# A change to a kernel

A Trainium2 kernel in raw Bass. Each change is traced through the code before it is run; then its result is given, and at the end why.

## The inputs

From the reference program:

~~~python
D_MODEL = 2048
BATCH = 1
SEQ = 512
DEPTH = 1
N_MIXERS = 4
N_SWA = (DEPTH + 3) // N_MIXERS
N_RWKV = (DEPTH + 2) // N_MIXERS
N_MLSTM = (DEPTH + 1) // N_MIXERS
N_FOX = DEPTH // N_MIXERS
SWA_HEAD_DIM = 64
SWA_HEADS = D_MODEL // SWA_HEAD_DIM
SWA_KV_HEADS = SWA_HEADS // 8
SWA_GROUP = SWA_HEADS // SWA_KV_HEADS
SWA_WIDTH = SWA_HEADS * SWA_HEAD_DIM
SWA_KV_WIDTH = SWA_KV_HEADS * SWA_HEAD_DIM
SWA_IN = 2 * SWA_WIDTH + 2 * SWA_KV_WIDTH
SWA_WINDOW = 128
SWA_BLOCK = 128
REL_BUCKETS = 32
REL_MAX_DIST = 128
RWKV_HEAD_DIM = 64
RWKV_HEADS = D_MODEL // RWKV_HEAD_DIM
RWKV_DECAY_LORA = 96
RWKV_AAA_LORA = 96
RWKV_N_MIX = 6
MLSTM_HEADS = 8
MLSTM_V_DIM = D_MODEL // MLSTM_HEADS
MLSTM_QK_DIM = MLSTM_V_DIM // 2
MLSTM_QK_WIDTH = MLSTM_HEADS * MLSTM_QK_DIM
MLSTM_V_WIDTH = MLSTM_HEADS * MLSTM_V_DIM
MLSTM_IN = 2 * MLSTM_QK_WIDTH + 3 * MLSTM_V_WIDTH + 2 * MLSTM_HEADS
MLSTM_CHUNK = 128
FOX_HEAD_DIM = 64
FOX_HEADS = D_MODEL // FOX_HEAD_DIM
FOX_BLOCK = 128
def setup_inputs(seed=0):
    out = dict(first_inputs(seed))
    for name, value in second_inputs(seed + 1).items():
        if name != "x":
            out[name + "_2"] = value
    return out
def setup_inputs(seed=0):
    import zlib
    import numpy as np
    out = dict(_drawn_inputs(seed))
    spreads = {}
    factors = {'swa_norm': 4.499,
     'swa_q_gain': 8.0,
     'swa_k_gain': 8.0,
     'swa_sinks': 8.0,
     'norm_w_2': 3.905,
     'q_norm_w_2': 8.0,
     'k_norm_w_2': 7.46,
     'lambda_q1_2': 4.056,
     'lambda_k1_2': 2.952,
     'subln_w_2': 8.0}
    for name, (base, spread) in spreads.items():
        noise = np.random.default_rng([zlib.crc32(name.encode()), seed]).standard_normal(out[name].shape)
        drawn = base * np.exp(spread * noise) if base else spread * noise
        out[name] = __import__('jax').numpy.asarray(drawn.astype(out[name].dtype))
    for name, factor in factors.items():
        out[name] = (out[name] * factor).astype(out[name].dtype)
    return out
~~~

## The kernel

This version passes the check below. Parts that the changes do not touch are left out, as marked.

~~~python
import math
from contextlib import ExitStack
import numpy as np
import concourse.bass as bass
from concourse import mybir
P = 128
TOK = 512
META = 16
ALL = META + TOK
D = 2048
KC = D // P
NB = TOK // P
QTR = KC // 4
POINTS = 8
HEADS, KV, HD = 32, 4, 64
SWA_K = HEADS * HD
SWA_V = SWA_K + KV * HD
SWA_GATE = SWA_V + KV * HD
UNITS = 4
BUCKETS, MAX_DIST = 32, 128
# ... lines 21 to 27 left out
MASKED = -1e30
F32, F32R, BF16 = mybir.dt.float32, mybir.dt.float32r, mybir.dt.bfloat16
ALU, ACT = mybir.AluOpType, mybir.ActivationFunctionType
AX_X = mybir.AxisListType.X
TILES2 = [("dfq", 4096, (0,), False), ("dfk", 5120, (1, 2), True), ("dfv", 6144, (3, 0), True),
          ("dfg", 7168, (1,), False), ("sbq", 0, (2,), False), ("sbk", 1024, (3, 0), True),
          ("sbv", 2048, (1, 2), True), ("sbg", 3072, (3,), False)]
# ... lines 35 to 39 left out
def shape_constants():
# ... lines 41 to 46 left out
    before = (k < m).astype(f)
# ... lines 48 to 56 left out
    causal = np.zeros((P, ALL), f)
# ... lines 58 to 69 left out
def build(nc, x, rel_bias, norm1, w_in1, q_gain1, k_gain1, sinks, w_out1, meta, norm2, w_in2, q_gain2, k_gain2,
          lq1, lk1, lq2, lk2, subln, w_out2, c_mats, c_rope, c_causal, c_strict, c_rel, rel_rows, x1, out):
    with ExitStack() as ctx:
        def sb(name, shape, dt=F32, scope=ctx):
            return scope.enter_context(nc.sbuf_tensor(name, shape, dt))
# ... lines 75 to 84 left out
        ident, head_ones, ones, before = (mats[:, i, :] for i in range(4))
        gnorm = sb("gnorm", [P, 2, KC])
        row_eps = sb("row_eps", [P, NB])
        gains = sb("gains", [P, 6])
        ssq = sb("ssq", [P, 2, NB + 1])
        rstd = sb("rstd", [P, 2, NB + 1])
        eps = sb("eps", [P, 2])
        chain_raw = sb("chain_raw", [P, ALL])
        shared = ExitStack()
        qd = sb("qd", [P, 2, TOK], F32R, scope=shared)
        shared.close()
        chain_sq = sb("chain_sq", [P, ALL])
        chain_rs = sb("chain_rs", [P, ALL])
        gate_e = sb("gate_e", [P, TOK])
        shared = ExitStack()
        gate_raw = sb("gate_raw", [P, TOK], scope=shared)
# ... lines 101 to 110 stand in the diff
        relc = sb("relc", [BUCKETS, 2, REL_COLS], scope=rel)
        relb = sb("relb", [HEADS, REL_COLS], scope=rel)
        rel.close()
# ... lines 114 to 130 left out
        one.close()
        two = ctx
        rope = sb("rope", [P, 2, ALL], scope=two)
        causal = sb("causal", [P, ALL], scope=two)
        rs2 = sb("rs2", [P, ALL], scope=two)
# ... lines 136 to 142 stand in the diff
        sbv = sb("sbv", [P, NB, P], scope=two)
        sbvm = sb("sbvm", [META, P], scope=two)
        ssg = sb("ssg", [P, TOK], scope=two)
        att = sb("att", [P, 6, ALL], scope=two)
        work = att[:, 0:2, :]
        prob = att[:, 2:4, :]
        wts = att[:, 4:6, :]
        metar = att[0:META, :, :].rearrange("p a n -> p (a n)")[:, 0:D]
        wmeta = sb("wmeta", [P, NB, META], scope=two)
        shared = ExitStack()
# ... lines 153 to 166 stand in the diff
        kd_m = sb("kd_m", [P, 2, 2, META], F32R, scope=two)
        x1_sq = sbq
        def ps(name, shape):
            return ctx.enter_context(nc.psum_tensor(name, shape, F32))
        G = ps("G", [P, 4, TOK])
        S = ps("S", [P, 2, TOK])
        T = ps("T", [P, TOK])
        O = ps("O", [P, TOK])
# ... lines 175 to 207 left out
        used = {n: sem("used_" + n) for n, *_ in TILES2}
# ... lines 209 to 213 left out
        d_sm, d_smn, d_min, d_s, d_neg, d_exp, d_mid, d_w, d_t, d_pT, d_pv, d_tm, d_ptm, d_pvm = (
# ... lines 215 to 221 left out
        df_hi, df_lo = sem("df_hi"), sem("df_lo")
        def after(eng, s, value):
            if not isinstance(value, int) or value > 0:
                eng.wait_ge(s, value)
# ... lines 226 to 245 left out
        SB_LATER = {7 + 4 * n: n for n in range(NB)}
        SB_A = {6 + 4 * n: n for n in range(NB + 1)}
        SB_PV = {8 + 4 * n: n for n in range(NB + 1)}
# ... lines 249 to 254 stand in the diff
            a = P * (NB - n)
            return P, a, max(a - META, 0)
        def sb_mask(n):
# ... lines 258 to 260 left out
        def _(sp):
            def weights(tile, slot, w_v, col):
                for part, s in enumerate((raw_in[slot], raw_late[slot])):
                    c = slice(part * KC // 2, part * KC // 2 + KC // 2)
                    after(sp, w_lo, 4 * (tile - 2) + 2 * part + 2)
# ... lines 266 to 389 left out
        def _(pe):
# ... lines 391 to 466 left out
            def swa_scores(u, g, j):
                a, width = (0, P) if j == 0 else (P * (j - 1), 2 * P)
# ... lines 469 to 577 left out
            def out2_tile(i, half):
# ... lines 579 to 583 left out
                if first:
                    pe.wait_ge(used["sbk"], N2)
                    pe.wait_ge(used["sbv"], N2)
# ... lines 587 to 606 left out
            def value_rows(two, count, first, rest):
                after(pe, v_raw, count)
                for t in range(NB):
                    pe.transpose(G[:, two[0], P * t:P * t + P], chain_raw[:, first + P * t:first + P * t + P], ident)
                pe.transpose(G[0:META, two[1], 0:P], chain_raw[:, rest:rest + META], ident).then_inc(v_t, 1)
            def finish(h, ti, p):
                name, _, two, _ = TILES2[ti]
                if name in ("dfq", "dfk"):
                    if p == 2:
                        norm_stat(two, 2 * h + ti + 1)
                if name in ("dfv", "sbv") and p == 1:
                    if name == "dfv":
                        value_rows(two, 2 * h + 1, META, 0)
                    else:
# ... lines 621 to 633 stand in the diff
                    j, c = n // 2, n % 2
# ... lines 635 to 642 stand in the diff
                    j = DF_T[m]
                    after(pe, d_w, 4 * h + j + 1)
                    after(pe, d_min, h + 1)
                    after(pe, d_pT, 4 * h + j)
                    for t in range(j + 1):
                        mm = pe.transpose(T[:, P * t:P * t + P], wts[:, j % 2, META + P * t:META + P * t + P], ident)
                    mm.then_inc(d_t, 1)
                if m in DF_PV:
                    j = DF_PV[m]
                    after(pe, d_pT, 4 * h + j + 1)
                    if j == 0:
                        after(pe, used["dfv"], h + 1)
                        after(pe, b_out, h)
                    for t in range(j + 1):
                        mm = pe.matmul(O[:, P * j:P * j + P], dfv[:, t, :], pT2[:, P * t:P * t + P],
                                       start=(j == 0 and t == 0), stop=False, skip_group_check=True)
                    mm.then_inc(d_pv, 1)
                if m == 22:
                    after(pe, d_pT, 4 * h + NB)
                    for j in range(NB):
                        mm = pe.transpose(T[0:META, P * j:P * j + P], wmeta[:, j, :], ident)
# ... lines 664 to 670 stand in the diff
                    pe.matmul(T[:, :], ones, chain_sq[:, 0:TOK], start=True, stop=True).then_inc(d_stat, 1)
            def sb_step(h, m):
                if m in SB_Z:
                    n = SB_Z[m]
                    size, a, q = sb_tile(n)
                    if n == 0:
                        after(pe, used["sbk"], h + 1)
                        after(pe, used["sbq"], h + 1)
# ... lines 679 to 682 left out
                    pe.matmul(S[0:size, n % 2, 0:TOK - q], sbk[:, a:a + size], sbq[:, q:TOK], start=True,
                              stop=False, skip_group_check=True).then_inc(b_z, 1)
                if m in SB_C:
# ... lines 686 to 698 left out
                    for part in (lk_h, lk_l):
                        mm = pe.matmul(z, exact[0:size, 2, 0:size], part[0:size, 0:TOK - q], start=False,
                                       stop=part is lk_l, skip_group_check=True)
                    mm.then_inc(b_c, 1)
                if m in SB_PV:
# ... lines 704 to 706 left out
                    if n == 0:
                        after(pe, used["sbv"], h + 1)
                        after(pe, d_out, h + 1)
                    v = sbv[:, NB - n, :] if n else sbvm[:, :]
                    pe.matmul(O[:, q:TOK], v, prob[0:size, n % 2, 0:TOK - q], start=(n == 0), stop=(n == NB),
                              skip_group_check=True).then_inc(b_pv, 1)
            def head(h, attend):
                for ti, (name, _, two, with_meta) in enumerate(TILES2):
                    for owner, back in OWNERS2[name]:
                        if owner in ("dfq", "dfk"):
# ... lines 717 to 722 stand in the diff
                        if isinstance(h, int) and h == 0 and ti == 0 and p == 6:
                            pe.wait_ge(sq_sum, KC)
                            pe.wait_ge(meta_f, 1)
                            pe.matmul(O[:, :], ones, x1_sq[:, :], start=True, stop=True).then_inc(n2_stat, 1)
# ... lines 727 to 730 left out
                        elif attend:
# ... lines 732 to 747 left out
        def _(act):
# ... lines 749 to 765 left out
            def split(pair, slot, quarter, loaded):
# ... lines 767 to 772 left out
                A(wh[:, slot, q, :], raw[:, slot, q, :], ACT.Copy).then_inc(w_hi, 1)
# ... lines 774 to 778 left out
            def x_hi_of(c):
                act.wait_ge(t_done, c + 1)
                A(xh[:, c, META:ALL], x_bank(c), ACT.Copy, scale=gnorm[:, 0, c:c + 1]).then_inc(x_hi, 1)
# ... lines 782 to 800 left out
            A(rstd[:, 0, 0:NB], ssq[:, 0, 0:NB], ACT.Ln, bias=eps[:, 0:1], scale=1.0 / D).then_inc(rs_done, 1)
# ... lines 802 to 844 left out
            def swa_evict(u, j):
                width = P if j == 0 else 2 * P
# ... lines 847 to 856 left out
            def swa_exp(u, g, j):
                width = P if j == 0 else 2 * P
# ... lines 859 to 865 left out
            def swa_pT(u, j):
                width = 2 * P if j == 0 else 4 * P
# ... lines 868 to 949 left out
            def meta_rstd():
                act.wait_ge(m_ssq, 1)
                r = rstd[0:META, 1, 0:1]
                A(r, ssq[0:META, 1, 2:3], ACT.Ln, bias=eps[0:META, 0:1], scale=1.0 / D).then_inc(m_rs, 1)
                act.wait_ge(m_rs, 1)
                A(r, r, ACT.Exp, scale=-0.5).then_inc(m_rs, 1)
            def second_constants():
                act.wait_ge(lam_mid, 2)
                A(lam[:, 2:4], lam[:, 0:2], ACT.Exp).then_inc(lam_mid, 1)
                for n, m in enumerate((ident, strict[:, 0, :], strict[:, 1, :], strict[:, 2, :])):
                    A(exact[:, n, :], m, ACT.Copy).then_inc(exact_ok, 1)
            def meta_hi_part():
                act.wait_ge(meta_f, 1)
                A(xh[:, :, 0:META], later[:, 0:META * KC].rearrange("p (c m) -> p c m", c=KC), ACT.Copy).then_inc(meta_hi, 1)
# ... lines 964 to 989 left out
            def finish(h, ti, p):
                name, _, two, _ = TILES2[ti]
                if name in ("dfq", "dfk"):
                    count = 2 * h + ti + 1
                    if p == 0:
# ... lines 995 to 997 left out
                        width = ALL if ti else TOK
                        A(chain_sq[:, 0:width], chain_raw[:, 0:width], ACT.Square).then_inc(n_raw, 1)
                    if p == 3:
                        after(act, n_stat, count)
                        for b, (a, e) in zip(two, ((0, TOK),) if ti == 0 else ((0, ALL // 2), (ALL // 2, ALL))):
                            last = A(chain_rs[:, a:e], G[:, b, 0:e - a], ACT.Ln, bias=eps[:, 0:1], scale=1.0 / HD)
                        last.then_inc(n_ln, 1)
                        after(act, n_ln, count)
                        width = TOK if ti == 0 else ALL
                        A(chain_rs[:, 0:width], chain_rs[:, 0:width], ACT.Exp, scale=-0.5).then_inc(n_rs, 1)
                    if p == 5:
                        buf, width = (dfk, ALL) if ti else (dfq, TOK)
                        after(act, n_kn, count)
                        for base in (0, HD):
                            for to, of in ((0, ROT // 2), (ROT // 2, 0)):
                                act.dma_start(chain_rs[base + to:base + to + ROT // 2, 0:width],
                                              buf[base + of:base + of + ROT // 2, 0:width]).then_inc(n_rot, 16)
                if name in ("dfv", "sbv"):
                    n = 1 if name == "dfv" else 2
                    if p == 2:
                        after(act, v_t, 2 * h + n)
                        if name == "dfv":
# ... lines 1020 to 1028 stand in the diff
                    after(act, e_raw, n + 1)
                    A(gate_e[:, :], (dsg if name == "dfg" else ssg)[:, :], ACT.Exp, scale=-1.0).then_inc(e_gate, 1)
                    after(act, e_gate, 3 * n + 1)
                    A(gate_e[:, :], gate_e[:, :], ACT.Ln, bias=1.0).then_inc(e_gate, 1)
                    after(act, e_gate, 3 * n + 2)
                    A(gate_e[:, :], gate_e[:, :], ACT.Exp, scale=-1.0).then_inc(e_gate, 1)
            def df_split(h, p):
                if p == 3:
                    after(act, used["dfq"], h + 1)
                    after(act, used["dfk"], h + 1)
                    for c in range(2):
                        lo, hi = HD * c, HD * c + HD
                        A(qd[lo:hi, c, :], dfq[lo:hi, :], ACT.Copy).then_inc(df_hi, 1)
                if p in (4, 5):
                    after(act, b_c, 5 * h)
# ... lines 1044 to 1050 stand in the diff
                        lo, hi = HD * c, HD * c + HD
                        for to in (lo, HD - lo):
                            A(kd_m[to:to + HD, c, 0, :], dfk[lo:hi, 0:META], ACT.Copy).then_inc(df_hi, 1)
            def df_step(h, m):
                if m in DF_EXP:
                    n = DF_EXP[m]
                    j = n // 2
                    width = META + P * (j + 1)
                    after(act, d_neg, 8 * h + n + 1)
                    after(act, d_w, 4 * h + j)
                    if n < 2:
                        after(act, b_pv, 5 * h)
                    A(prob[:, n % 2, 0:width], work[:, n % 2, 0:width], ACT.Exp, bias=st2[:, 1, n:n + 1], scale=-1.0,
                      accum_out=st2[:, 2, n:n + 1]).then_inc(d_exp, 1)
                if m in DF_PT:
                    j = DF_PT[m]
                    after(act, d_t, 4 * h + j + 1)
                    after(act, d_pv, 4 * h + j)
                    if j == 0:
                        after(act, d_pvm, h)
                    A(pT2[:, 0:P * (j + 1)], T[:, 0:P * (j + 1)], ACT.Copy).then_inc(d_pT, 1)
# ... lines 1072 to 1078 stand in the diff
                    A(chain_sq[:, 0:TOK], O[:, :], ACT.Square).then_inc(d_sq, 1)
                if m == 28:
                    after(act, d_stat, h + 1)
                    A(chain_rs[:, 0:TOK], T[:, :], ACT.Ln, bias=eps[:, 1:2], scale=1.0 / P).then_inc(d_ln, 1)
                    after(act, d_ln, h + 1)
                    A(chain_rs[:, 0:TOK], chain_rs[:, 0:TOK], ACT.Exp, scale=-0.5).then_inc(d_rs, 1)
            def sb_step(h, m):
                if m in SB_Z:
                    n = SB_Z[m]
                    size, _, q = sb_tile(n)
                    z, e = S[0:size, n % 2, 0:TOK - q], wts[0:size, n % 2, 0:TOK - q]
# ... lines 1090 to 1099 left out
                if m in SB_A:
# ... lines 1101 to 1107 left out
                    A(prob[0:size, n % 2, 0:TOK - q], S[0:size, n % 2, 0:TOK - q], ACT.Exp).then_inc(b_a, 1)
                if m in SB_SPLIT:
# ... lines 1110 to 1113 left out
                    A(lk_h[0:size, 0:TOK - q], work[0:size, n % 2, 0:TOK - q], ACT.Copy).then_inc(b_kh, 1)
                if m in SB_LATER:
# ... lines 1116 to 1118 left out
                    A(later_h[:, q:TOK], later[:, q:TOK], ACT.Copy).then_inc(b_lh, 1)
            def head(h, attend):
                for ti in range(len(TILES2)):
                    for p in range(POINTS):
# ... lines 1123 to 1132 left out
                        if isinstance(h, int) and h == 0 and ti == 0 and p == 7:
                            act.wait_ge(n2_stat, 1)
                            A(rs2[:, META:ALL], O[:, :], ACT.Ln, bias=eps[:, 0:1], scale=1.0 / D).then_inc(n2_rs, 1)
# ... lines 1136 to 1143 left out
            def out2_copy(c, i, half):
                after(act, y_t, c + 1)
                after(act, y_out[half], 16 * i)
                A((gate_raw if half else gate_e)[:, :], T[:, :], ACT.Copy).then_inc(y_sum, 1)
# ... lines 1148 to 1168 left out
        def _(dve):
            V = nc.vector
            def split(pair, slot, quarter):
                dve.wait_ge(w_hi, 4 * (2 * pair + slot) + quarter + 1)
                q = slice(QTR * quarter, QTR * quarter + QTR)
                V.tensor_tensor(wl[:, slot, q, :], raw[:, slot, q, :], wh[:, slot, q, :].bitcast(F32),
                                ALU.subtract).then_inc(w_lo, 1)
            V.memset(ssq[:, :, :], 1.0)
            V.memset(eps[:, 0:1], EPS)
            V.memset(eps[:, 1:2], SUBLN_EPS).then_inc(sets_ok, 1)
            def row_sum(t):
                V.tensor_tensor_reduce(kl2[:, :, :].rearrange("p a b -> p (a b)"), rows[:, t, :], rows[:, t, :], 1.0, 0.0,
                                       ALU.mult, ALU.add, ssq[:, 0, t:t + 1]).then_inc(sq_dve, 1)
            def x_bank(c):
                return S[:, c % 2, :] if c % 4 < 2 else G[:, c % 4, :]
            def x_lo_of(c):
                dve.wait_ge(x_hi, c + 1)
                V.scalar_tensor_tensor(out=xl[:, c, META:ALL], in0=x_bank(c), scalar=gnorm[:, 0, c:c + 1],
                                       in1=xh[:, c, META:ALL].bitcast(F32), op0=ALU.mult,
                                       op1=ALU.subtract).then_inc(x_lo, 1)
            dve.wait_ge(gain_t, 1)
            V.tensor_copy(gnorm[:, :, :].rearrange("p n c -> p (n c)"), T[:, 0:2 * KC]).then_inc(gain_ok, 1)
# ... lines 1191 to 1203 left out
            for t in range(NB):
                V.tensor_scalar(diag[:, t, :], ident, rstd[:, 0, t:t + 1], None, ALU.mult).then_inc(diag_ok, 1)
# ... lines 1206 to 1210 left out
            V.tensor_scalar(sink[:, 0, :], sink[:, 1, :], -1.0, None, ALU.mult).then_inc(sink_ok, 1)
            dve.wait_ge(rel_mm, 1)
            V.scalar_tensor_tensor(out=relb[:, :], in0=T[0:HEADS, 0:REL_COLS], scalar=HD ** 0.5, in1=relc[:, 1, :],
                                   op0=ALU.mult, op1=ALU.add).then_inc(rel_ok, 1)
            def kv_evict(g):
# ... lines 1216 to 1219 left out
                V.tensor_tensor(chain_raw[:, 0:TOK], G[:, g, :], rs1[:, :], ALU.mult).then_inc(kv_ev, 1)
            def kv_finish(g):
# ... lines 1222 to 1224 left out
                V.scalar_tensor_tensor(out=qn[0:HD, :], in0=chain_raw[0:HD, 0:TOK], scalar=gains[0:HD, 1:2],
                                       in1=chain_rs[0:HD, 0:TOK], op0=ALU.mult, op1=ALU.mult).then_inc(kv_n, 1)
# ... lines 1227 to 1229 left out
            def kv_split(g):
                for half in range(2):
                    dve.wait_ge(kv_hi, 2 * g + 1 + half)
                    V.tensor_tensor(kl2[HD * half:HD * half + HD, g, :], qn[0:HD, :], kh2[0:HD, g, :].bitcast(F32),
                                    ALU.subtract).then_inc(kv_lo, 1)
# ... lines 1235 to 1243 left out
            def swa_bias(i, u, g, j):
                width = P if j == 0 else 2 * P
# ... lines 1246 to 1255 left out
            def swa_scale(u, j):
                width = P if j == 0 else 2 * P
# ... lines 1258 to 1266 left out
            def swa_out(i, u, g, half):
# ... lines 1268 to 1270 left out
                for hh in range(2):
                    lo, hi = HD * hh, HD * hh + HD
# ... lines 1273 to 1287 left out
            def swa_step(i, u, g, m):
                if m == 0:
                    for hh in range(2):
                        lo, hi = HD * hh, HD * hh + HD
                        after(dve, q_hi, 2 * u + 1 + hh)
                        V.tensor_tensor(qs[HD - lo:P - lo, hh, :], G[lo:hi, 0, :], qs[lo:hi, hh, :].bitcast(F32),
                                        ALU.subtract).then_inc(q_lo, 1)
                if m == 2:
# ... lines 1296 to 1298 left out
                    V.scalar_tensor_tensor(out=of(rq[:, 0, :]), in0=of(G[:, 2, 0:2 * NB]), scalar=1.0 / HD,
                                           in1=row_eps[:, :].rearrange("p (j a) -> p j a", a=1).broadcast_to([P, NB, 2]),
                                           op0=ALU.mult, op1=ALU.add).then_inc(q_var, 1)
# ... lines 1302 to 1335 left out
            def mixed_lo(base):
                for c in range(KC):
                    dve.wait_ge(split_hi, base + c + 1)
                    V.tensor_tensor(xl[:, c, META:ALL], mixed[:, c, :], xh[:, c, META:ALL].bitcast(F32),
                                    ALU.subtract).then_inc(split_lo, 1)
            def x1_add(c, half):
# ... lines 1342 to 1345 left out
                V.tensor_tensor(mixed[:, ds(c, 1), :].rearrange("p a n -> p (a n)"), G[:, half, :],
                                (gate_e if half else chain_rs)[:, 0:TOK], ALU.add).then_inc(x1_sum, 1)
            def x1_squares(c, half):
# ... lines 1349 to 1352 left out
                else:
                    dve.wait_ge(sq_sum, c)
                    V.tensor_tensor(x1_sq[:, :], x1_sq[:, :], sq, ALU.add).then_inc(sq_sum, 1)
            def x1_lo(c):
                dve.wait_ge(x_hi, KC + c + 1)
                V.scalar_tensor_tensor(out=xl[:, c, META:ALL], in0=mixed[:, c, :], scalar=gnorm[:, 1, c:c + 1],
                                       in1=xh[:, c, META:ALL].bitcast(F32), op0=ALU.mult,
                                       op1=ALU.subtract).then_inc(x_lo, 1)
# ... lines 1361 to 1367 left out
            def meta_scale():
                dve.wait_ge(m_sq, 2)
                V.tensor_tensor(ssq[0:META, 1, 2:3], ssq[0:META, 1, 0:1], ssq[0:META, 1, 1:2], ALU.add).then_inc(m_ssq, 1)
# ... lines 1371 to 1376 stand in the diff
                                           ALU.mult, ALU.add, lam[:, n:n + 1]).then_inc(lam_mid, 1)
            def lambda_done():
                dve.wait_ge(lam_mid, 3)
                V.scalar_tensor_tensor(out=lam[:, 4:5], in0=lam[:, 3:4], scalar=LAM_INIT, in1=lam[:, 2:3],
                                       op0=ALU.subtract, op1=ALU.subtract).then_inc(lam_ok, 1)
            def meta_columns():
                dve.wait_ge(meta_t, 1)
                meta_cols = later[:, 0:META * KC].rearrange("p (c m) -> p c m", c=KC)
                V.tensor_tensor(meta_cols, O[:, 0:META * KC].rearrange("p (c m) -> p c m", c=KC),
                                gnorm[:, 1, :].rearrange("p (c a) -> p c a", a=1).broadcast_to([P, KC, META]),
                                ALU.mult).then_inc(meta_f, 1)
            def meta_low():
                meta_cols = later[:, 0:META * KC].rearrange("p (c m) -> p c m", c=KC)
                dve.wait_ge(meta_hi, 1)
                V.tensor_tensor(xl[:, :, 0:META], meta_cols, xh[:, :, 0:META].bitcast(F32), ALU.subtract).then_inc(meta_lo, 1)
# ... lines 1392 to 1421 left out
            def finish(h, ti, p):
                name, _, two, _ = TILES2[ti]
                if name in ("dfq", "dfk"):
                    count = 2 * h + ti + 1
                    buf = dfk if ti else dfq
                    width = ALL if ti else TOK
                    if p == 0:
                        after(dve, tile_done, T_HEAD + 8 * h + ti + 1)
                        after(dve, v_t, 2 * h)
                        after(dve, used["dfq"] if ti else used["dfk"], h + ti)
                        scaled_out(chain_raw, two, n_evict)
                    if p == 4:
                        after(dve, n_rs, count)
                        V.scalar_tensor_tensor(out=buf[:, :], in0=chain_raw[:, 0:width], scalar=gains[:, 2 + ti:3 + ti],
                                               in1=chain_rs[:, 0:width], op0=ALU.mult, op1=ALU.mult).then_inc(n_kn, 1)
                    if p == 7:
                        after(dve, n_rot, 64 * count)
                        V.tensor_tensor(chain_sq[:, 0:width], chain_rs[:, 0:width], rope[:, 1, ALL - width:ALL],
                                        ALU.mult).then_inc(n_mid, 1)
                        V.tensor_tensor(buf[:, :], buf[:, :], rope[:, 0, ALL - width:ALL], ALU.mult).then_inc(n_mid, 1)
                        after(dve, n_mid, 2 * count)
                        V.tensor_tensor(buf[:, :], buf[:, :], chain_sq[:, 0:width], ALU.add).then_inc(used[name], 1)
                if name in ("dfv", "sbv") and p == 0:
                    n = 1 if name == "dfv" else 2
                    after(dve, tile_done, T_HEAD + 8 * h + ti + 1)
# ... lines 1447 to 1452 stand in the diff
                    V.scalar_tensor_tensor(out=sbq[:, :], in0=G[:, two[0], :], scalar=SBH ** -0.5,
                                           in1=rs2[:, META:ALL], op0=ALU.mult, op1=ALU.mult).then_inc(used["sbq"], 1)
                if name == "sbk" and p == 0:
                    after(dve, tile_done, T_HEAD + 8 * h + ti + 1)
                    after(dve, b_z, 5 * h)
                    scaled_out(sbk, two, used["sbk"])
                if name in ("dfg", "sbg") and p == 0:
# ... lines 1460 to 1463 left out
                    V.tensor_tensor(gate[:, :], G[:, two[0], :], rs2[:, META:ALL], ALU.mult).then_inc(e_raw, 1)
                    after(dve, e_gate, 3 * n)
                    V.tensor_tensor(gate[:, :], gate[:, :], gate_e[:, :], ALU.mult).then_inc(used[name], 1)
            def df_split(h, p):
# ... lines 1468 to 1509 stand in the diff
                    width = META + P * (j + 1)
                    done = 16 * h + 4 * j
                    after(dve, d_exp, 8 * h + 2 * j + 2)
                    V.reciprocal(st2[:, 3, 2 * j:2 * j + 2], st2[:, 2, 2 * j:2 * j + 2]).then_inc(d_mid, 1)
                    after(dve, d_mid, done + 1)
                    V.tensor_tensor(st2[:, 3, 2 * j + 1:2 * j + 2], st2[:, 3, 2 * j + 1:2 * j + 2], lam[:, 4:5],
                                    ALU.mult).then_inc(d_mid, 1)
                    after(dve, d_mid, done + 2)
                    V.tensor_scalar(prob[:, 1, 0:width], prob[:, 1, 0:width], st2[:, 3, 2 * j + 1:2 * j + 2], None,
                                    ALU.mult).then_inc(d_mid, 1)
                    after(dve, d_mid, done + 3)
                    after(dve, d_t, 4 * h + j - 1)
                    V.scalar_tensor_tensor(out=wts[:, j % 2, 0:width], in0=prob[:, 0, 0:width],
                                           scalar=st2[:, 3, 2 * j:2 * j + 1], in1=prob[:, 1, 0:width], op0=ALU.mult,
# ... lines 1524 to 1529 stand in the diff
                                           in1=chain_rs[:, 0:TOK], op0=ALU.mult, op1=ALU.mult).then_inc(d_norm, 1)
                    after(dve, d_norm, h + 1)
                    V.tensor_tensor(mixed[:, ds(N2 + h, 1), :].rearrange("p a n -> p (a n)"), chain_sq[:, 0:TOK],
                                    dsg[:, :], ALU.mult).then_inc(d_out, 1)
            def sb_step(h, m):
                if m == 0:
                    after(dve, d_s, 8 * h + 8)
                    V.memset(later[:, :], 0.0).then_inc(b_zero, 1)
                if m in SB_A and SB_A[m] < NB:
# ... lines 1539 to 1545 left out
                    V.tensor_tensor(later[0:size, q:TOK], later[0:size, q:TOK], work[0:size, n % 2, 0:TOK - q],
                                    ALU.add).then_inc(b_sum, 1)
                if m in SB_LK:
# ... lines 1549 to 1559 left out
                    V.tensor_tensor(work[0:size, n % 2, 0:masked], work[0:size, n % 2, 0:masked],
                                    before[0:size, of:of + masked], ALU.mult).then_inc(b_lk, 1)
                if m in SB_SPLIT:
# ... lines 1563 to 1565 left out
                    V.tensor_tensor(lk_l[0:size, 0:TOK - q], work[0:size, n % 2, 0:TOK - q],
                                    lk_h[0:size, 0:TOK - q].bitcast(F32), ALU.subtract).then_inc(b_kl, 1)
                if m in SB_LATER:
# ... lines 1569 to 1571 left out
                    V.tensor_tensor(later_l[:, q:TOK], later[:, q:TOK], later_h[:, q:TOK].bitcast(F32),
                                    ALU.subtract).then_inc(b_ll, 1)
                if m == 27:
                    after(dve, b_pv, 5 * h + 5)
                    V.tensor_tensor(mixed[:, ds(h, 1), :].rearrange("p a n -> p (a n)"), O[:, :], ssg[:, :],
                                    ALU.mult).then_inc(b_out, 1)
# ... lines 1578 to 1642 left out
~~~

## The check

Each version is built for the chip and then run in the instruction-level simulator with its race detector on. The run must end, and the outputs must be finite and agree with the reference within bounds. A version can fail by a data race, a semaphore race, a deadlock, NaN or inf, wrong values, a read of memory that it has not written, or a refusal by the build. The simulator fills memory that was never written with NaN and refuses most reads of bytes that still belong to an earlier tile.

## Change 1, to the kernel above

~~~diff
--- before.py
+++ after.py
@@ -101,10 +101,10 @@
         y_col = sb("y_col", [P, TOK], scope=shared)
         shared.close()
         shared = ExitStack()
-        kd_h = sb("kd_h", [P, 2, TOK], F32R, scope=shared)
+        lk_l = sb("lk_l", [P, TOK], F32R, scope=shared)
+        later_h = sb("later_h", [P, TOK], F32R, scope=shared)
         shared.close()
-        lk_l = sb("lk_l", [P, TOK], F32R)
-        later_h = sb("later_h", [P, TOK], F32R)
+        kd_h = sb("kd_h", [P, 2, ALL], F32R)
         one = ExitStack()
         rel = ExitStack()
         relw = sb("relw", [BUCKETS, HEADS], scope=rel)
@@ -136,7 +136,7 @@
         dfq = sb("dfq", [P, TOK], scope=two)
         dfk = sb("dfk", [P, ALL], scope=two)
         dfv = sb("dfv", [P, NB, P], scope=two)
-        dfvm = sb("dfvm", [META, P], scope=two)
+        meta_v = sb("meta_v", [P, P], F32R, scope=two)
         dsg = sb("dsg", [P, TOK], scope=two)
         sbq = sb("sbq", [P, TOK], scope=two)
         sbk = sb("sbk", [P, ALL], scope=two)
@@ -153,14 +153,17 @@
         pT2 = sb("pT2", [P, TOK], scope=shared)
         strict = pT2[:, 0:3 * P].rearrange("p (n m) -> p n m", n=3)
         shared.close()
+        shared = ExitStack()
+        meta_p = sb("meta_p", [P, TOK], F32R, scope=shared)
+        shared.close()
         lk_h = sb("lk_h", [P, TOK], F32R, scope=two)
         shared = ExitStack()
-        kd_l = sb("kd_l", [P, 2, TOK], F32R, scope=shared)
+        later = sb("later", [P, TOK], scope=shared)
+        later_l = sb("later_l", [P, TOK], F32R, scope=shared)
         shared.close()
-        later = sb("later", [P, TOK], scope=two)
-        later_l = sb("later_l", [P, TOK], F32R, scope=two)
+        kd_l = sb("kd_l", [P, 2, ALL], F32R, scope=two)
         exact = sb("exact", [P, 4, P], F32R, scope=two)
-        smeta = sb("smeta", [P, 2 * NB, META], scope=two)
+        smeta = sb("smeta", [P, 2, META], scope=two)
         st2 = sb("st2", [P, 4, 2 * NB], scope=two)
         lamv = ssg[:, 0:4 * HD].rearrange("p (n d) -> p n d", n=4)
         lam = sb("lam", [P, 6], scope=two)
@@ -249,6 +252,8 @@
         SWA_S = {3: 0, 5: 1, 7: 2, 9: 3}
         SWA_T = {7: 0, 9: 1, 11: 2, 13: 3}
         SWA_PV = {8: 0, 10: 1, 12: 2, 14: 3}
+        def df_keys(j):
+            return (0 if j < NB - 1 else META, META + P * (j + 1))
         def sb_tile(n):
             if n == 0:
                 return META, NB * P, TOK - META
@@ -621,13 +626,11 @@
                         value_rows(two, 2 * h + 2, 0, TOK)
             def df_step(h, m):
                 if m == 0:
-                    after(pe, df_lo, 10 * h + 10)
+                    after(pe, df_lo, 12 * h + 11)
                     after(pe, d_ln, h)
-                    for j in range(NB):
-                        for c in range(2):
-                            n = 2 * j + c
-                            mm = pe.matmul(T[:, 2 * META * n:2 * META * n + 2 * META], qd[:, c, P * j:P * j + P],
-                                           kd_m[:, c, :, :].rearrange("p s m -> p (s m)"), start=True, stop=True)
+                    for c in range(2):
+                        mm = pe.matmul(T[:, 2 * META * c:2 * META * c + 2 * META], qd[:, c, TOK - P:TOK],
+                                       kd_m[:, c, :, :].rearrange("p s m -> p (s m)"), start=True, stop=True)
                     mm.then_inc(d_sm, 1)
                 if m in DF_S:
                     n = DF_S[m]
@@ -635,8 +638,9 @@
                     after(pe, d_neg, 8 * h + n - 1)
                     if n < 2:
                         after(pe, b_a, 5 * h)
+                    a, e = df_keys(j)
                     for part in (kd_h, kd_l):
-                        mm = pe.matmul(S[:, n % 2, 0:P * (j + 1)], qd[:, c, P * j:P * j + P], part[:, c, 0:P * (j + 1)],
+                        mm = pe.matmul(S[:, n % 2, 0:e - a], qd[:, c, P * j:P * j + P], part[:, c, a:e],
                                        start=part is kd_h, stop=part is kd_l)
                     mm.then_inc(d_s, 1)
                 if m in DF_T:
@@ -664,7 +668,8 @@
                     mm.then_inc(d_tm, 1)
                 if m == 24:
                     after(pe, d_ptm, h + 1)
-                    pe.matmul(O[:, :], dfvm[:, :], pT2[0:META, :], start=False, stop=True,
+                    after(pe, df_lo, 12 * h + 12)
+                    pe.matmul(O[:, :], meta_v[:, :], meta_p[:, :], start=False, stop=True,
                               skip_group_check=True).then_inc(d_pvm, 1)
                 if m == 27:
                     after(pe, d_sq, h + 1)
@@ -717,6 +722,8 @@
                             after(pe, n_ln, 2 * (h - back) + (1 if owner == "dfq" else 2))
                         elif owner in ("dfg", "sbg"):
                             after(pe, e_raw, 2 * (h - back) + (1 if owner == "dfg" else 2))
+                        elif owner == "dfv":
+                            after(pe, df_lo, 12 * (h - back) + 1)
                         else:
                             after(pe, used[owner], h + 1 - back)
                     def at_point(p, ti=ti):
@@ -1020,9 +1027,12 @@
                             after(act, d_pvm, h)
                         else:
                             after(act, b_pv, 5 * h)
-                        rows_v, meta_v = (dfv, dfvm) if name == "dfv" else (sbv, sbvm)
-                        A(rows_v[:, :, :], G[:, two[0], :].rearrange("p (t n) -> p t n", t=NB), ACT.Copy)
-                        A(meta_v[:, :], G[0:META, two[1], 0:P], ACT.Copy).then_inc(used[name], 1)
+                        A((dfv if name == "dfv" else sbv)[:, :, :], G[:, two[0], :].rearrange("p (t n) -> p t n", t=NB),
+                          ACT.Copy)
+                        if name == "dfv":
+                            A(meta_v[HD:HD + META, :], G[0:META, two[1], 0:P], ACT.Copy)
+                        A(meta_v[0:META, :] if name == "dfv" else sbvm[:, :], G[0:META, two[1], 0:P],
+                          ACT.Copy).then_inc(used[name], 1)
                 if name in ("dfg", "sbg") and p == 0:
                     n = 2 * h + (0 if name == "dfg" else 1)
                     after(act, used["sbg" if name == "dfg" else "dfg"], h if name == "dfg" else h + 1)
@@ -1044,7 +1054,7 @@
                     c = p - 4
                     lo, hi = HD * c, HD * c + HD
                     for to in (lo, HD - lo):
-                        A(kd_h[to:to + HD, c, :], dfk[lo:hi, META:ALL], ACT.Copy).then_inc(df_hi, 1)
+                        A(kd_h[to:to + HD, c, :], dfk[lo:hi, :], ACT.Copy).then_inc(df_hi, 1)
                 if p == 6:
                     after(act, d_sm, h)
                     for c in range(2):
@@ -1072,7 +1082,9 @@
                 if m == 23:
                     after(act, d_tm, h + 1)
                     after(act, d_pv, 4 * h + NB)
-                    A(pT2[0:META, :], T[0:META, :], ACT.Copy).then_inc(d_ptm, 1)
+                    A(meta_p[0:META, :], T[0:META, :], ACT.Copy).then_inc(df_hi, 1)
+                    after(act, df_hi, 11 * h + 11)
+                    A(meta_p[HD // 2:HD // 2 + META, :], meta_p[0:META, :].bitcast(F32), ACT.Copy).then_inc(d_ptm, 1)
                 if m == 25:
                     after(act, d_pvm, h + 1)
                     after(act, used["dfk"], h + 1)
@@ -1371,6 +1383,7 @@
                 dve.wait_ge(m_rs, 2)
                 V.tensor_scalar(metar, metar, rstd[0:META, 1, 0:1], None, ALU.mult).then_inc(meta_rows, 1)
                 V.memset(rs2[:, 0:META], 1.0)
+                V.tensor_scalar(meta_v[:, :], ident, 0.0, None, ALU.mult)
             def lambda_of():
                 for n in range(2):
                     V.tensor_tensor_reduce(lamv[:, 2 * n, :], lamv[:, 2 * n, :], lamv[:, 2 * n + 1, :], 1.0, 0.0,
@@ -1447,6 +1460,11 @@
                     after(dve, used["dfk"], h + 1)
                     after(dve, v_t, 2 * h + n - 1)
                     scaled_out(chain_raw, two, v_raw)
+                if name == "dfv" and p == 3:
+                    after(dve, used["dfv"], h + 1)
+                    after(dve, d_pvm, h)
+                    V.tensor_tensor(meta_v[HD // 2:HD // 2 + META, :], G[0:META, two[1], 0:P],
+                                    meta_v[0:META, :].bitcast(F32), ALU.subtract).then_inc(df_lo, 1)
                 if name == "sbq" and p == 0:
                     after(dve, tile_done, T_HEAD + 8 * h + ti + 1)
                     after(dve, b_z, 5 * h)
@@ -1468,42 +1486,43 @@
                 if p == 4:
                     for c in range(2):
                         lo, hi = HD * c, HD * c + HD
-                        after(dve, df_hi, 10 * h + c + 1)
+                        after(dve, df_hi, 11 * h + c + 1)
                         V.tensor_tensor(qd[HD - lo:P - lo, c, :], dfq[lo:hi, :], qd[lo:hi, c, :].bitcast(F32),
                                         ALU.subtract).then_inc(df_lo, 1)
                 if p in (5, 6):
                     c = p - 5
                     lo, hi = HD * c, HD * c + HD
                     for to in (lo, HD - lo):
-                        after(dve, df_hi, 10 * h + 2 * c + 3)
-                        V.tensor_tensor(kd_l[to:to + HD, c, :], dfk[lo:hi, META:ALL], kd_h[lo:hi, c, :].bitcast(F32),
+                        after(dve, df_hi, 11 * h + 2 * c + 3)
+                        V.tensor_tensor(kd_l[to:to + HD, c, :], dfk[lo:hi, :], kd_h[lo:hi, c, :].bitcast(F32),
                                         ALU.subtract).then_inc(df_lo, 1)
                 if p == 7:
                     for c in range(2):
                         lo, hi = HD * c, HD * c + HD
                         for to in (lo, HD - lo):
-                            after(dve, df_hi, 10 * h + 2 * c + 7)
+                            after(dve, df_hi, 11 * h + 2 * c + 7)
                             V.tensor_tensor(kd_m[to:to + HD, c, 1, :], dfk[lo:hi, 0:META], kd_m[lo:hi, c, 0, :].bitcast(F32),
                                             ALU.subtract).then_inc(df_lo, 1)
             def df_step(h, m):
                 if m == 0:
                     after(dve, d_sm, h + 1)
-                    V.tensor_reduce(smeta[:, :, :], T[:, 0:4 * NB * META].rearrange("p (n s m) -> p n m s", s=2, m=META),
+                    V.tensor_reduce(smeta[:, :, :], T[:, 0:4 * META].rearrange("p (n s m) -> p n m s", s=2, m=META),
                                     AX_X, ALU.add).then_inc(d_smn, 1)
                     after(dve, d_smn, 2 * h + 1)
                     V.tensor_scalar(smeta[:, :, :], smeta[:, :, :], -1.0, None, ALU.mult).then_inc(d_smn, 1)
                     after(dve, d_smn, 2 * h + 2)
-                    V.tensor_reduce(st2[:, 0, :], smeta[:, :, :], AX_X, ALU.min).then_inc(d_min, 1)
+                    V.tensor_reduce(st2[:, 0, 2 * NB - 2:2 * NB], smeta[:, :, :], AX_X, ALU.min).then_inc(d_min, 1)
                 if m in DF_S:
                     n = DF_S[m]
-                    width = P * (n // 2 + 1)
+                    a, e = df_keys(n // 2)
                     after(dve, d_exp, 8 * h + n - 1)
-                    if n == 0:
+                    if n == 2 * NB - 2:
                         after(dve, d_min, h + 1)
                     after(dve, d_s, 8 * h + n + 1)
-                    V.tensor_copy(work[:, n % 2, 0:META], smeta[:, n, :])
-                    V.tensor_tensor_reduce(work[:, n % 2, META:META + width], S[:, n % 2, 0:width],
-                                           causal[:, ALL - width:ALL], -1.0, st2[:, 0, n:n + 1], ALU.add, ALU.min,
+                    if a:
+                        V.tensor_copy(work[:, n % 2, 0:META], smeta[:, n % 2, :])
+                    V.tensor_tensor_reduce(work[:, n % 2, a:e], S[:, n % 2, 0:e - a], causal[:, ALL - e + a:ALL], -1.0,
+                                           st2[:, 0, n:n + 1] if a else -2.0 * MASKED, ALU.add, ALU.min,
                                            st2[:, 1, n:n + 1]).then_inc(d_neg, 1)
                 if m in DF_W:
                     j = DF_W[m]
@@ -1524,6 +1543,10 @@
                                            op1=ALU.add).then_inc(d_mid, 1)
                     after(dve, d_mid, done + 4)
                     V.tensor_copy(wmeta[:, j, :], wts[:, j % 2, 0:META]).then_inc(d_w, 1)
+                if m == 23:
+                    after(dve, df_hi, 11 * h + 11)
+                    V.tensor_tensor(meta_p[HD:HD + META, :], T[0:META, :], meta_p[0:META, :].bitcast(F32),
+                                    ALU.subtract).then_inc(df_lo, 1)
                 if m == 29:
                     after(dve, d_rs, h + 1)
                     V.scalar_tensor_tensor(out=chain_sq[:, 0:TOK], in0=O[:, :], scalar=gains[:, 4:5],
~~~

### Trace

1. The hunks, in order.
- Allocation: `lk_l` and `later_h` become the closed-scope aliases, and `kd_h` [P,2,ALL] F32R is the lasting tensor.
- `dfvm` is replaced by `meta_v` [P,P] F32R.
- New `meta_p` [P,TOK] F32R in a closed scope just before `lk_h`. `later` and `later_l` alias `kd_l` [P,2,ALL]. `smeta` shrinks to [P,2,META].
- New `df_keys(j)`.
- PE `m == 0`: waits `df_lo` 12h+11; two matmuls into T[:, 0:64].
- PE scores: S[:, n%2, 0:e-a] from `part[:, c, a:e]`.
- PE `m == 24`: waits `df_lo` 12h+12; matmul `meta_v` × `meta_p` over 128 partitions into O.
- PE owner wait for dfv: `df_lo` 12(h-back)+1.
- ACT `p == 2`: copies G[0:16, two[1]] into `meta_v[64:80]` and `meta_v[0:16]`.
- ACT `kd_h` copy covers all 528 columns.
- ACT `m == 23`: T[0:16] to `meta_p[0:16]` (`df_hi`), then to `meta_p[32:48]` (`d_ptm`).
- DVE: `meta_v` zeroed by `ident` × 0.
- DVE dfv `p == 3`: `meta_v[32:48]` low part, `df_lo`.
- DVE `df_split`: waits on `df_hi` go to 11h; wider `kd_l`.
- DVE `df_step`: smaller `smeta`, new score slices, initial value `-2.0 * MASKED`.
- DVE `m == 23`: `meta_p[64:80]` low part, `df_lo`.

2. Do the `df_hi` counts close? Per head ACT adds 2 (`qd`, p 3), 4 (`kd_h`, p 4 and 5), 4 (`kd_m`, p 6) and 1 (`m == 23`), total 11. The `qd` waits are 11h+1 and 11h+2; the `kd_h` waits 11h+3 and 11h+5 name the `to = lo` copy; the `kd_m` waits are 11h+7 and 11h+9. For h = 1 these are 12, 13, 14, 16, 18, 20, and the last increment gives 22 = 11·1+11. Counts agree.

3. Do the `df_lo` counts close? Per head DVE adds 1 (dfv p 3), 2, 4, 4 and 1 (`m == 23`), total 12. The wait 12h+11 assumes the dfv increment comes first in the head, and 12h+12 is the last one. For h = 0 these are 11 and 12; for h = 1, 23 and 24. The lines that call `df_split` are left out. The owner wait `12 * (h - back) + 1` for back = 1, h = 0 is -11, which `after` skips for an int. The arithmetic holds.

4. Are the score shapes legal? `df_keys` gives (0,144), (0,272), (0,400) and (16,528). The widths 144, 272, 400, 512 each fit one bank of S. The mask `causal[:, ALL - e + a:ALL]` starts at 384, 256, 128, 16, with the same widths; the old starts were 400, 272, 144, 16, so 16 more columns in front are used for j < 3. The contents of `causal` are left out. The initial value 2e30 for a min is finite in fp32. For n = 6, 7, `st2[:, 0, 6:8]` is written at `m == 0` and guarded by `after(dve, d_min, h + 1)` at n = 6. Nothing fails here.

5. Is `meta_v` fully written before the `m == 24` matmul? `V.tensor_scalar(meta_v[:, :], ident, 0.0, None, ALU.mult)` covers all 128 partitions under that name. Rows 0:16, 32:48 and 64:80 are rewritten each head, after `d_pvm` h. The zeroing carries no increment, and the lines tying it to ACT's later writes are left out. Coverage is complete.

6. Is `meta_p` fully written? The matmul `pe.matmul(O[:, :], meta_v[:, :], meta_p[:, :], ...)` reads partitions 0 to 127 of the moving operand. The printed writers of `meta_p` cover only 0:16, 32:48 and 64:80. Partitions 16:32, 48:64 and 80:128 are never written under that name. Its scope closes at once, so `lk_h`, of the same shape, takes the same bytes. In head 0 the stick-breaking steps follow the differential ones: `V.memset(later...)` waits `d_s` 8h+8, and PE's `b_pv` waits `d_out` h+1. So those rows hold either nothing (NaN, and 0 × NaN spoils O) or bytes of `lk_h` or of an earlier closed-scope tensor. The zero rows of `meta_v` do not stop the read. What used those bytes in the first layer is left out. This is a fault at `m == 24` of head 0.

7. What happens one step earlier, at `m == 23`, on bank T? ACT runs `A(meta_p[0:META, :], T[0:META, :], ACT.Copy).then_inc(df_hi, 1)`. DVE waits `df_hi` 11h+11 before `V.tensor_tensor(meta_p[HD:HD + META, :], T[0:META, :], meta_p[0:META, :]...)`. The two reads of T are therefore ordered. ACT's second copy reads `meta_p[0:16]` and writes 32:48, disjoint from DVE's 64:80. The next write of T is PE at `m == 27`, after PE waited `df_lo` 12h+12. No conflict arises.

8. Is the new DVE read of G guarded? It waits `used["dfv"]` h+1, attached to the last ACT copy out of G[0:16, two[1]], so it does not overlap ACT on that bank. For dfv `two` is (3, 0), so this is bank 0. The next PE writer of that bank, sbk with (3, 0), is held by the owner wait on `df_lo`; `OWNERS2` is left out. The write `meta_v[64:80]` has no increment of its own, but the Trainium skill (PSUM — Partial Sum Buffer) states that the ScalarE queue is strict FIFO, and the next copy carries `used`.

9. Are the operands legal? Start partitions 0, 32 and 64 are quadrant starts. Each new DVE `tensor_tensor` has one PSUM input and one SBUF input, both at partition 0. `meta_v` and `meta_p` are both F32R and are written by engine ops with F32R outputs. The pairing hi×hi (0:16), lo×hi (32:48), hi×lo (64:80) is a correct split product.

10. Space grows by about 128 B each for `kd_h` and `kd_l` and shrinks by 384 B for `smeta`; `meta_p` is an alias. The total cannot be formed from the printed lines.

11. Do the aliases race? `kd_h` and `kd_l` still share bytes with `lk_l`, `later_h`, `later`, `later_l`; ACT waits `b_c` 5h before writing `kd_h`. For `meta_p` against `lk_h`, ACT writes at `m == 23`, while PE's reads of `lk_h` in the `SB_C` matmuls may interleave in the step schedule; the waits around `SB_SPLIT` are left out. If the two loops of steps run one after the other, as the shared O and its waits `b_out` h and `d_out` h+1 indicate, head h-1's reads finished before `d_pv`, and the later `lk_h` write follows `d_pvm` only through unseen waits. This race is possible but not shown.

12. Weighing. The read in step 6 happens on every schedule: 80 of the 128 partitions of `meta_p` have no printed writer under that name, and the matmul at `m == 24` of head 0 reads them. The simulator refuses most reads of bytes that belong to another tile, which would come before any NaN reaches O. The races in steps 5 and 11 rest on unseen lines. A pass would need those rows to hold finite data that the simulator accepts. The forecast is a refused read of unwritten or foreign bytes, with NaN as the second outcome.

Verdict before the run: it reads memory that it has not written, or goes out of bounds (chance of passing: 17 in 100).

### Result

The version read memory that it had not written, or went out of bounds.

~~~text
RuntimeError: Attempt to read data for sbuf tensor meta_p (id: 62) accessed memory that's potentially conflicting with
  - pT2 (line 74, 
~~~

## Trying a fix

Step 6 found this: the read of `meta_p` (id: 62) is the `m == 24` matmul. The conflicting owner is `pT2`, whose closed scope starts at the same bytes; line 74 is the `sb` helper. The message is cut after it. All `meta_p` rows need fresh writes every head.

~~~diff
--- before.py
+++ after.py
@@ -1083,5 +1083,5 @@
                     after(act, d_tm, h + 1)
                     after(act, d_pv, 4 * h + NB)
-                    A(meta_p[0:META, :], T[0:META, :], ACT.Copy).then_inc(df_hi, 1)
+                    A(meta_p[:, :], T[:, :], ACT.Copy).then_inc(df_hi, 1)
                     after(act, df_hi, 11 * h + 11)
                     A(meta_p[HD // 2:HD // 2 + META, :], meta_p[0:META, :].bitcast(F32), ACT.Copy).then_inc(d_ptm, 1)
~~~

One ACT copy now writes all 128 rows of `meta_p` after `d_pv` has released `pT2`. Rows 16 to 127 of T hold finite transposed weights from the j = 3 step, and zero rows of `meta_v` cancel the unused ones. Both later writers already wait for `df_hi` 11h+11, so counts and space stay. The remaining risk is the unshown ordering around `meta_v` zeroing and `lk_h`; passing is likely. Chance of passing: 77 in 100.

The patched version passed the check.

The pass confirms that a full-width write of `meta_p` satisfies the check; the patched version was not run on a chip. It removes the read that the simulator refused: all 128 rows are written under the name `meta_p` in every head before the `m == 24` read. The patch gives up no part of the change and adds no wait. By the code it only quiets the check: rows outside the three groups receive the j = 3 weights from T, which the `pT2` copy had already left in those bytes, and zero rows of `meta_v` cancel them as before. The forecast's remaining risk was a guess at left-out lines.

## Why change 1 failed

The check sets the rule: most reads of bytes that still belong to an earlier tensor are refused. Before the change, the matmul read only `pT2[0:META, :]`, just written under that name. By the code only the checker objects: the stale rows hold finite weights and meet zeroed rows of `meta_v` (not run on a chip).

The trace in hindsight. Step 6 decided it. One clause of step 11 is false: if the two loops of steps run one after the other, the later `lk_h` write follows `d_pvm` through a printed wait, because ACT itself writes `lk_h` and waits `after(act, d_pvm, h + 1)` at `m == 25`. Step 3 ties an order to the wrong wait: 12h+11 counts the eleven increments before `m == 23` in whatever order they come, and only the owner wait needs the `dfv` increment to come first. Step 6 named `lk_h` as the sharer and left the owner as "an earlier closed-scope tensor", although the closed scope of `pT2` is printed just above. The NaN alternative of steps 6 and 12 falls away, because the `pT2` copy at j = 3 fills those bytes in all 128 partitions. Steps 3, 4, 5, 8, 10 and 11 rested partly on left-out lines. The doubts of steps 5 and 11, the zeroing of `meta_v` without an increment and the `lk_h` alias, both stand in the patched version, and there the simulator did not object.

To carry over. When a change adds a tensor in a scope that closes over shared bytes list what each instruction reads of it, what was written under the new name before that read, and the tensors allocated just before and after it. Zero rows in the other operand do not excuse the read in the simulator.
